# A change to a kernel

A Trainium2 kernel in Tile. Each change is traced through the code before it is run; then its result is given, and at the end why.

## The inputs

From the reference program:

~~~python
D_MODEL = 1024
BATCH = 1
SEQ = 1024
DEPTH = 1
GRID_W = 64
CTX_LEN = 256
RET_HEADS = 4
RET_DK = 128
RET_DV = 128
RET_CHUNK = 128
GLA_HEADS = 4
GLA_DK = 64
GLA_DV = 128
GLA_RANK = 16
GLA_TAU = 16.0
GLA_CHUNK = 64
RET_WIDTH = RET_HEADS * RET_DV
GLA_WIDTH = GLA_HEADS * GLA_DV
D_MIX = RET_WIDTH + GLA_WIDTH
D_FF = 2816
N_MOD = 9
ROPE_BASE = 10000.0
EPS = 1e-6
IN_WIDTHS = (RET_HEADS * RET_DK, RET_HEADS * RET_DK, RET_WIDTH, RET_WIDTH,
             GLA_HEADS * GLA_DK, GLA_HEADS * GLA_DK, GLA_WIDTH, GLA_WIDTH, GLA_RANK, GLA_RANK)
IN_COLS = sum(IN_WIDTHS)
IN_SPLITS = tuple(int(v) for v in np.cumsum(IN_WIDTHS)[:-1])
kernel_name = "hybrid_retention_gla_macaron_dit"
~~~

The reference program's inputs, by name, type and shape:

~~~text
x: float32 [1, 1024, 1024]
c: float32 [1, 1024]
ctx: float32 [1, 256, 1024]
c_ctx: float32 [1024]
ada_w: float32 [1, 1024, 9216]
ada_b: float32 [1, 9216]
norm1_w: float32 [1, 1024]
ffn1_w1: float32 [1, 1024, 2816]
ffn1_w3: float32 [1, 1024, 2816]
ffn1_w2: float32 [1, 2816, 1024]
norm2_w: float32 [1, 1024]
w_in: float32 [1, 1024, 3616]
ret_decay_f: float32 [1, 4]
ret_decay_b: float32 [1, 4]
ret_norm_w: float32 [1, 512]
gla_gate_w_f: float32 [1, 16, 256]
gla_gate_b_f: float32 [1, 256]
gla_gate_w_b: float32 [1, 16, 256]
gla_gate_b_b: float32 [1, 256]
gla_norm_w: float32 [1, 512]
w_out: float32 [1, 1024, 1024]
norm3_w: float32 [1, 1024]
ffn2_w1: float32 [1, 1024, 2816]
ffn2_w3: float32 [1, 1024, 2816]
ffn2_w2: float32 [1, 2816, 1024]
final_norm_w: float32 [1024]
~~~

## The kernel

This version passes the check below. Parts that the changes do not touch are left out, as marked.

~~~python
from contextlib import ExitStack
import numpy as np
import concourse.bass as bass
import concourse.tile as tile
from concourse import mybir
from concourse._compat import with_exitstack
F32 = mybir.dt.float32
F32R = mybir.dt.float32r
AF = mybir.ActivationFunctionType
ALU = mybir.AluOpType
PSUM = bass.MemoryType.PSUM
P = 128
D = 1024
KD = D // P
DFF = 2816
NF = DFF // P
LAT = 1024
CTX = 256
EPS = 1e-6
TGS = ((0, 512), (512, 512), (1024, 256))
ALLTG = (0, 1, 2)
LATTG = (0, 1)
class Trunk:
    def __init__(self, ctx, tc, I, out):
        self.tc, self.nc, self.I, self.out = tc, tc.nc, I, out
        self.ctx = ctx
        self.uid = 0
        self.cp = ctx.enter_context(tc.tile_pool(name="cp", bufs=1))
        self.hp = ctx.enter_context(tc.tile_pool(name="hp", bufs=1))
        self.mixd = self.nc.dram_tensor("mixd", (D, LAT), F32, kind="Internal").ap()
        self.xd = self.nc.dram_tensor("xd", (D, LAT), F32, kind="Internal").ap()
        for n, s in (("cgk", (256, CTX)), ("crk", (512, CTX)), ("cgv", (CTX, 512)), ("crv", (CTX, 512)), ("s0g", (4, P, P)),
                     ("s0r", (4, P, 2, P))):
            setattr(self, n, self.nc.dram_tensor(n, s, F32, kind="Internal").ap())
    def n(self, base):
        self.uid += 1
        return f"{base}_{self.uid}"
    def tile(self, pool, shape, dtype, tag, bufs=1):
        return pool.tile(shape, dtype, tag=tag, name=self.n(tag), bufs=bufs)
    def split(self, src, hi, lo, eng=None):
        nc = self.nc
        nc.scalar.activation(hi, src, AF.Copy)
        (eng or nc.vector).tensor_tensor(out=lo, in0=src, in1=hi.bitcast(F32), op=ALU.subtract)
    def load_w(self, src, pool=None, eng=None):
        nc = self.nc
        wc, nraw, nw = self.ring
        n = src.shape[1]
        raw = self.tile(self.wp, [P, wc], F32, "raw", nraw)[:, :n]
        hi = self.tile(pool or self.wp, [P, wc], F32R, "whi", 1 if pool else nw)[:, :n]
        lo = self.tile(pool or self.wp, [P, wc], F32R, "wlo", 1 if pool else nw)[:, :n]
        with self.tc.high_priority(offset=0 if eng else WPRI):
            nc.sync.dma_start(raw, src)
            self.split(raw, hi, lo, eng)
        return hi, lo
    def mm3(self, ps, wa, xa, start, stop):
        nc = self.nc
        nc.tensor.matmul(ps, wa[0], xa[0], start=start, stop=False)
        nc.tensor.matmul(ps, wa[0], xa[1], start=False, stop=False)
        nc.tensor.matmul(ps, wa[1], xa[0], start=False, stop=stop)
    def consts(self):
        nc, I, cp = self.nc, self.I, self.cp
        self.ones = self.tile(cp, [P, P], F32, "ones")
        nc.vector.memset(self.ones, 1.0)
        self.mhalf = self.tile(cp, [P, 8], F32, "mhalf")
        nc.vector.memset(self.mhalf, -0.5)
        self.ident = self.tile(cp, [P, P], F32, "ident")
        nc.sync.dma_start(self.ident, I["ident"])
        self.cols = self.tile(cp, [P, I["cols"].shape[1]], F32, "cols")
        nc.sync.dma_start(self.cols, I["cols"])
    def cond(self):
        self.mod = [self.tile(self.cp, [P, 72], F32, "modl"), self.tile(self.cp, [P, 40], F32, "modc")]
        self.cs = [self.cond_row("c"), self.cond_row("c_ctx")]
    def cond_row(self, name):
        nc = self.nc
        t = self.tile(self.dp, [P, D], F32, "cond" + name)
        nc.sync.dma_start(t[0:1], self.I[name])
        for o in (0, 512):
            ps = self.psA()
            nc.tensor.matmul(ps, self.ones[0:1, :], t[0:1, o:o + 512], start=True, stop=True)
            nc.scalar.activation(t[:, o:o + 512], ps, AF.Silu)
        return t
    def mod_col(self, j, ctxs, pool=None):
        nc = self.nc
        hs = []
        for o in (0, 512):
            t = self.tile(pool, [P, 512], F32, "ada", 4) if pool and o else self.tile(self.dp, [P, 512], F32, "ada", 3)
            nc.sync.dma_start(t, self.I["adaT"][j, :, o:o + 512])
            hs.append(t)
        w = {1: "norm1_w", 4: "norm2_w", 7: "norm3_w"}.get(j // 8)
        for s in ctxs:
            m = self.mod[s][:, j:j + 1]
            for i, t in enumerate(hs):
                junk = self.tile(self.dp, [P, 512], mybir.dt.bfloat16, "junk", 1)
                nc.vector.tensor_tensor_reduce(out=junk, in0=t, in1=self.cs[s][:, 512 * i:512 * i + 512], scale=1.0,
                                               scalar=m if i else self.col("ada_b")[:, j:j + 1],
                                               op0=ALU.mult, op1=ALU.add, accum_out=m)
            if w:
                nc.vector.tensor_scalar(out=m, in0=m, scalar1=1.0, scalar2=self.col(w)[:, j % 8:j % 8 + 1],
                                        op0=ALU.add, op1=ALU.mult)
            elif j // 8 in (2, 8):
                nc.vector.tensor_scalar(out=m, in0=m, scalar1=0.5, scalar2=None, op0=ALU.mult)
    def mcol(self, m, s=0):
        return self.mod[s][:, 8 * m:8 * m + 8]
    def col(self, name):
        o, n = COLS[name]
        return self.cols[:, o:o + n]
    def scr(self, pool, tag, bufs=2):
        if self.small:
            return self.tile(pool, [P, CTX], F32, {"nacc": "ghi2", "nrb": "ghi2"}.get(tag, "glo2"), 2)
        return self.tile(pool, [P, 512], F32, tag, bufs)
    def rstd(self, xk, n, pool, eng=None, one=False):
        nc = self.nc
        nb = n // P
        acc = self.scr(pool, "nacc", 1)
        for k in range(KD):
            if k == 0:
                nc.scalar.activation(acc[:, :n], xk[k], AF.Square)
            else:
                sq = self.scr(pool, "nsq")
                nc.scalar.activation(sq[:, :n], xk[k], AF.Square)
                (eng or nc.vector).tensor_tensor(out=acc[:, :n], in0=acc[:, :n], in1=sq[:, :n], op=ALU.add)
        ps = self.psN()
        for b in range(nb):
            nc.tensor.matmul(ps[:, b:b + 1], acc[:, b * P:(b + 1) * P], self.ones[:, 0:1], start=True, stop=True)
        r = self.tile(pool, [P, 8], F32, "nr", 2)
        nc.vector.tensor_scalar(out=r[:, :nb], in0=ps[:, :nb], scalar1=1.0 / D, scalar2=EPS, op0=ALU.mult, op1=ALU.add)
        nc.gpsimd.tensor_tensor(out=r[:, :nb], in0=r[:, :nb], in1=self.mhalf[:, :nb], op=ALU.pow)
        pr = ps if one else self.psN()
        for b in range(nb):
            dg = self.tile(pool, [P, P], F32, "ndiag", 1 if self.small else 2)
            nc.vector.tensor_scalar(out=dg, in0=self.ident, scalar1=r[:, b:b + 1], scalar2=None, op0=ALU.mult)
            nc.tensor.matmul(pr[:, b * P:(b + 1) * P], self.ones, dg, start=True, stop=True)
        rb = self.scr(pool, "nrb")
        nc.scalar.copy(rb[:, :n], pr[:, :n])
        return rb[:, :n]
    def norm_k(self, tg, k, a, b, rb, pool):
        nc = self.nc
        n = TGS[tg][1]
        t = self.scr(pool, "nt")[:, :n]
        hi, lo = self.h[tg][k]
        nc.vector.scalar_tensor_tensor(out=t, in0=self.x[tg][k], scalar=a[:, k:k + 1], in1=rb, op0=ALU.mult, op1=ALU.mult)
        nc.scalar.activation(hi, t, AF.Identity, bias=b[:, k:k + 1])
        nc.vector.scalar_tensor_tensor(out=lo, in0=t, scalar=b[:, k:k + 1], in1=hi.bitcast(F32), op0=ALU.add,
                                       op1=ALU.subtract)
    def norm_mod(self, tg, a, b, pool):
        rb = self.rstd(self.x[tg], TGS[tg][1], pool)
        for k in range(KD):
            self.norm_k(tg, k, a, b, rb, pool)
    def alloc_h(self, tgs, pool):
        for tg in tgs:
            n = TGS[tg][1]
            self.h[tg] = [(self.tile(pool, [P, n], F32R, f"hh{tg}{k}"), self.tile(pool, [P, n], F32R, f"hl{tg}{k}"))
                          for k in range(KD)]
    def ffn(self, w1, w3, w2, gates, tgs, last, pool, ws, first, between=None, done=None, after=None, prep=None):
        nc, I = self.nc, self.I
        g = {}
        def s1(ps, tg):
            n = TGS[tg][1]
            s = self.tile(pool, [P, 512], F32, "silu", 3)
            nc.scalar.activation(s[:, :n], ps[:, :n], AF.Silu)
            return s
        def s3(ps, s, f, tg):
            n = TGS[tg][1]
            nc.vector.tensor_tensor(out=s[:, :n], in0=s[:, :n], in1=ps[:, :n], op=ALU.mult)
            hi = self.tile(pool, [P, n], F32R, f"ghi{tg}", 2)
            lo = self.tile(pool, [P, n], F32R, f"glo{tg}", 2)
            self.split(s[:, :n], hi, lo)
            g[f, tg] = (hi, lo)
        def Y(fs, order, after=None):
            w = [self.load_w(I[w2][f]) for f in fs]
            for tg, o, n in order:
                for m in range(KD):
                    ps = self.psB()
                    for i, f in enumerate(fs):
                        self.mm3(ps[:, :n], [t[:, m * P:(m + 1) * P] for t in w[i]], [t[:, o:o + n] for t in g[f, tg]],
                                 i == 0, i == len(fs) - 1)
                    x = self.x[tg][m][:, o:o + n]
                    nc.vector.scalar_tensor_tensor(out=x, in0=ps[:, :n], scalar=gates[int(tg == 2)][:, m:m + 1],
                                                   in1=x, op0=ALU.mult, op1=ALU.add)
                if after:
                    after(tg, o, n)
        def H(w, tg):
            ps = self.psB() if tg == 2 else self.psA()
            self.proj(w, tg, ps)
            return ps
        def pair(f, tgs):
            w = self.load_w(I[w1][f])
            ss = {tg: s1(H(w, tg), tg) for tg in tgs}
            w = self.load_w(I[w3][f])
            for tg in tgs:
                s3(H(w, tg), ss[tg], f, tg)
        rng = lambda tgs: [(tg, 0, TGS[tg][1]) for tg in tgs]
        def first_k(pss, ids, tg, k):
            for i in ids:
                self.mm3(pss[i], self.wslice(ws[i], k), self.h[tg][k], k == 0, k == KD - 1)
        for tg in first:
            pss = [self.psB() if tg else self.psA() for _ in range(4)]
            late = 3 if prep and tg == 0 else 0
            if prep:
                prep(tg, -1)
# ... lines 201 to 206 left out
                        first_k(pss, range(2, 4), tg, kk)
            for f in range(2):
                s3(pss[2 * f + 1], s1(pss[2 * f], tg), f, tg)
        prev, cur = (0, 1), first
        for f in range(2, NF, 2):
            w = self.load_w(I[w1][f])
            ss = {tg: s1(H(w, tg), tg) for tg in cur}
            if f > 2 and prev:
                Y(prev, rng(cur))
            w = self.load_w(I[w3][f])
            for tg in cur:
                s3(H(w, tg), ss[tg], f, tg)
            if between:
                between(f)
            if f == 2:
                Y(prev, rng(cur))
            pair(f + 1, cur)
            prev = (f, f + 1)
            if f == 2 and cur != tgs:
                rest = [tg for tg in tgs if tg not in cur]
                Y(prev, rng(cur))
                for q in ((0, 1), (2, 3)):
                    for e in q:
                        pair(e, rest)
                    Y(q, rng(rest))
                prev, cur = None, tgs
        if done:
            done()
        Y(prev, last, after)
    def first_w(self, w1, w3, pool, eng=None):
        I = self.I
        return [self.load_w(I[n][f], pool if (n, f) == (w3, 1) else None, eng) for f in range(2) for n in (w1, w3)]
    def load_x(self, pools, tgs, ks=tuple(range(KD))):
        nc, I = self.nc, self.I
        for tg in tgs:
            o, n = TGS[tg]
            self.x.setdefault(tg, [])
            for k in ks:
                t = self.tile(pools[tg], [P, n], F32, f"x{tg}{k}")
                src = I["xT"][k * P:(k + 1) * P, o:o + n] if tg < 2 else I["ctxT"][k * P:(k + 1) * P, :]
                nc.sync.dma_start(t, src)
                self.x[tg].append(t)
    def pe_order(self):
        return self.tc.manual_schedule(engines={mybir.EngineType.PE})
    def lg_setup(self):
        nc, I, cp = self.nc, self.I, self.cp2
        x = self.tile(cp, [P, 8], F32, "lgx")
        nc.sync.dma_start(x, I["decay"].broadcast_to([P, 8]))
        e = self.tile(cp, [P, 8], F32, "lge")
        nc.vector.memset(e, float(np.e))
        u = self.tile(cp, [P, 8], F32, "lgu")
        nc.vector.tensor_scalar(out=u, in0=x, scalar1=-1.0, scalar2=None, op0=ALU.mult)
        nc.vector.tensor_tensor(out=u, in0=u, in1=x, op=ALU.min)
        nc.gpsimd.tensor_tensor(out=u, in0=e, in1=u, op=ALU.pow)
        t = self.tile(cp, [P, 8], F32, "lgt")
        nc.vector.tensor_scalar(out=t, in0=u, scalar1=2.0, scalar2=None, op0=ALU.add)
# ... lines 263 to 274 left out
        for i, (nm, s, pos) in enumerate((("f", 0, 2), ("f0", 0, 3), ("b", 4, 0), ("b1", 4, 1))):
            t = self.tile(cp, [P, 4], F32, "kd" + nm)
# ... lines 277 to 280 left out
        self.cdec = self.tile(cp, [P, 8], F32, "cdec")
        nc.scalar.activation(self.cdec, x, AF.Exp, scale=float(P))
    def mix_setup(self):
        nc, I, cp = self.nc, self.I, self.cp2
        self.tab = self.tile(cp, [P, POSC + 4], F32, "tab")
        nc.sync.dma_start(self.tab, I["tab"])
        self.lg_setup()
        self.wg = self.tile(cp, [64, 4 * P], F32, "wg")
# ... lines 289 to 293 left out
        self.p89Tc = self.tile(cp, [32, CTX], F32, "p89Tc")
        self.p89T = {}
    def masks(self, pool):
        nc = self.nc
        self.msk = {}
        for i, h in enumerate((2, 4, 8, 16)):
            t = self.tile(pool, [P, P], F32, "mskf", 1)
            nc.sync.dma_start(t, self.I["lvlmask"][i])
            m = self.tile(pool, [P, P], mybir.dt.uint8, f"msk{h}")
# ... lines 303 to 305 left out
        for h in (1, 2, 4, 8, 16):
            self.zq[h] = [self.tile(pool, [P, 512], F32, f"z{n}{h}") for n in "qk"]
            for t in self.zq[h]:
                nc.gpsimd.memset(t, 0.0)
    def wslice(self, w, k):
        return [t[:, k * P:(k + 1) * P] for t in w]
    def proj(self, w, tg, ps, ks=tuple(range(KD))):
        n = TGS[tg][1]
        for k in ks:
            self.mm3(ps[:, :n], self.wslice(w, k), self.h[tg][k], k == ks[0], k == ks[-1])
    def load_v(self, pr, gla, tgs):
        if gla and pr == 0 and tgs == (2,):
            src, per, width = self.I["wgv0c"], 3, 288
        elif gla and pr == 0:
            src, per, width = self.I["wgv0"], 4, 288
        else:
            src, per, width = (self.I["wgv1"] if gla else self.I["wrv"][pr]), 4, 256
        ws = [self.load_w(src[i]) for i in range(src.shape[0])]
        return lambda k: [t[:, (k % per) * width:(k % per + 1) * width] for t in ws[k // per]], width
    def proj_v(self, pr, gla, tgs, vt, pool, dst=None):
        nc = self.nc
        wk, width = self.load_v(pr, gla, tgs)
        for tg in tgs:
            n = TGS[tg][1]
            if width > 256:
                pT = self.psB()
            for c in range(n // P):
                ps = self.psA()
                for k in range(KD):
                    hh = [t[:, c * P:(c + 1) * P] for t in self.h[tg][k]]
                    self.mm3(ps[:, :width], hh, wk(k), k == 0, k == KD - 1)
                if dst is None:
                    nc.scalar.copy(vt[:, 4 * tg + c, :], ps[:, :256])
                else:
                    t = self.tile(pool, [P, 512], F32, "silu", 3)[:, :256]
                    nc.scalar.copy(t, ps[:, :256])
                    nc.sync.dma_start(dst[c * P:(c + 1) * P, pr * 256:(pr + 1) * 256], t)
                if width > 256:
                    r = self.tile(pool, [P, 32], F32, "p89", 2)
                    nc.scalar.copy(r, ps[:, 256:288])
                    nc.tensor.transpose(pT[:32, c * P:(c + 1) * P], r, self.ident)
            if width > 256:
                if tg == 2:
                    nc.scalar.copy(self.p89Tc, pT[:32, :n])
                else:
                    if tg == 0:
                        t = self.tile(pool, [64, n], F32, "p89T", 1)
                    self.p89T[tg] = t[32 * tg:32 * tg + 32]
                    nc.scalar.copy(self.p89T[tg], pT[:32, :n])
    def psA(self):
        return self.tile(self.pp, [P, 512], F32, "psa", 4)
    def psB(self):
        return self.tile(self.pp, [P, 512], F32, "psb", 4)
    def dup(self, dst, src, u, n):
        nc = self.nc
        s = src[64 * u:64 * u + 64, :n]
        nc.sync.dma_start(dst[0:64, :n], s)
        nc.sync.dma_start(dst[64:128, :n], s)
    def gates(self, h, p89T, n, pool, step, X, wo=0):
        nc = self.nc
        zp = self.psB()
        nc.tensor.matmul(zp[:, :n], self.wg[wo:wo + 32, h * P:(h + 1) * P], p89T, start=True, stop=True)
        bias = self.col("gla_b")[:, h:h + 1]
        a, gm = self.t2(pool), self.t2(pool)
        nc.scalar.activation(a[:, :n], zp[:, :n], AF.Abs, bias=bias)
        nc.vector.tensor_scalar(out=gm[:, :n], in0=zp[:, :n], scalar1=bias, scalar2=0.0, op0=ALU.add, op1=ALU.min)
        nc.scalar.activation(a[:, :n], a[:, :n], AF.Exp, scale=-1.0)
        nc.scalar.activation(a[:, :n], a[:, :n], AF.Ln, bias=1.0)
        nc.vector.tensor_tensor(out=gm[:, :n], in0=gm[:, :n], in1=a[:, :n], op=ALU.subtract)
        for o in range(0, n, P):
            nc.vector.tensor_tensor_scan(X[:, o:o + P], self.ones, gm[:, o:o + P], X[:, o - 1:o] if o % step else 0.0,
                                         ALU.mult, ALU.add)
        return gm
    def ctx_gla(self, h, pool):
# ... lines 380 to 386 left out
        X, E = self.t2(pool)[:, :n], self.t2(pool)[:, :n]
        gm = self.gates(h, self.p89Tc, n, pool, CTX, X)
        T = self.tile(pool, [P, 1], F32, "cT", 2)
        nc.vector.tensor_scalar(out=T, in0=X[:, n - 1:n], scalar1=1.0 / 16, scalar2=None, op0=ALU.mult)
        nc.vector.tensor_tensor(out=X[64:128], in0=X[64:128], in1=gm[64:128, :n], op=ALU.subtract)
        nc.scalar.activation(E[0:64], X[0:64], AF.Exp, bias=T[0:64], scale=-1.0 / 16)
        nc.scalar.activation(E[64:128], X[64:128], AF.Exp, scale=1.0 / 16)
        nc.vector.tensor_tensor(out=E, in0=E, in1=kd, op=ALU.mult)
        pt = self.psB()
        for c in range(2):
            nc.tensor.transpose(pt[:, c * P:(c + 1) * P], E[:, c * P:(c + 1) * P], self.ident)
        kt = self.t2(pool)
        nc.scalar.copy(kt[:, :n], pt[:, :n])
        ps = self.psB()
        for c in range(2):
            nc.tensor.matmul(ps[:, :P], kt[:, c * P:(c + 1) * P], vt[:, c, :], start=c == 0, stop=c == 1)
        s0 = self.t2(pool)
        nc.scalar.copy(s0[:, :P], ps[:, :P])
        nc.sync.dma_start(self.s0g[h], s0[:, :P])
    def ctx_ret(self, h, pool):
# ... lines 407 to 409 left out
        nc.sync.dma_start(vt, self.crv[:, h * P:(h + 1) * P].rearrange("(c p) e -> p c e", p=P))
        pt = self.psB()
        for c in range(2):
            nc.tensor.transpose(pt[:, c * P:(c + 1) * P], kc[:, c * P:(c + 1) * P], self.ident)
        kt = self.t2(pool)
        nc.scalar.copy(kt[:, :CTX], pt[:, :CTX])
        vd = self.t2(pool).rearrange("p (c d e) -> p c d e", c=2, d=2)
        for c in range(2):
            for d, cols in enumerate((("f0", "f"), ("b", "b1"))):
                nc.vector.tensor_scalar(out=vd[:, c, d, :], in0=vt[:, c, :], scalar1=self.kd[cols[c]][:, h:h + 1],
                                        scalar2=None, op0=ALU.mult)
        ps = self.psB()
        for c in range(2):
            nc.tensor.matmul(ps[:, :2 * P], kt[:, c * P:(c + 1) * P], vd[:, c], start=c == 0, stop=c == 1)
        s0 = self.t2(pool)
        nc.scalar.copy(s0[:, :2 * P], ps[:, :2 * P])
        nc.sync.dma_start(self.s0r[h], s0[:, :2 * P].rearrange("p (d e) -> p d e", d=2))
    def ctx_k(self, pool):
        nc, I = self.nc, self.I
        def feat(src, dst):
            w = self.load_w(src)
            ps = self.psB()
            self.proj(w, 2, ps)
            t = self.tile(pool, [P, 512], F32, "silu", 3)
            nc.scalar.copy(t[:, :CTX], ps[:, :CTX])
            nc.sync.dma_start(dst, t[:, :CTX])
        for pr in range(2):
# ... lines 437 to 439 left out
    def ctx_v(self, pool):
        for pr in range(2):
            self.proj_v(pr, True, (2,), None, pool, self.cgv)
        for pr in range(2):
            self.proj_v(pr, False, (2,), None, pool, self.crv)
    def t2(self, pool):
        return self.tile(pool, [P, 512], F32, "t2", NT2)
    def gate_proj(self, wsrc, pool):
        nc = self.nc
        w = self.load_w(wsrc)
        out = []
        for tg in LATTG:
            ps = self.psA()
            self.proj(w, tg, ps)
            t = self.tile(pool, [P, 512], F32, "sg", 4)
            nc.scalar.activation(t, ps, AF.Silu)
            out.append(t)
        return out
    def finish(self, on, tg, wcol, sg, hb, pool):
# ... lines 459 to 462 left out
        if sg is None:
            t = self.tile(pool, [P, 512], F32, "qk", 8)
            nc.scalar.activation(t, pt, AF.Copy, scale=wcol)
            self.late[hb, tg] = t
        else:
            mx = self.t2(pool)
            nc.vector.scalar_tensor_tensor(out=mx, in0=pt, scalar=wcol, in1=sg[tg], op0=ALU.mult, op1=ALU.mult)
            nc.sync.dma_start(self.mixd[hb * P:(hb + 1) * P, tg * 512:(tg + 1) * 512], mx)
    def pow_half(self, r, ss, scale):
        nc = self.nc
        n = r.shape[1]
        nc.vector.tensor_scalar(out=r, in0=ss, scalar1=scale, scalar2=EPS, op0=ALU.mult, op1=ALU.add)
        nc.gpsimd.tensor_tensor(out=r, in0=r, in1=self.mhalf[:, :n], op=ALU.pow)
    def gla_proj_pair(self, pr, pool):
        nc, I = self.nc, self.I
        vt = self.tile(pool, [P, 8, 256], F32, "vt", 2)
        self.proj_v(pr, True, LATTG, vt, pool)
        qk = []
        for nm in ("wgq", "wgk"):
            w = self.load_w(I[nm][pr])
            for tg in LATTG:
                ps = self.psA()
                self.proj(w, tg, ps)
                t = self.tile(pool, [P, 512], F32, "qk", 8)
# ... lines 487 to 489 left out
    def ret_proj(self, h, pool):
        nc, I = self.nc, self.I
        out = {}
        ws = [self.load_w(I[nm][h]) for nm in ("wrq", "wrk")]
        for tg in LATTG:
            rope = self.tile(pool, [P, 2, 512], F32, "rope", 1)
            nc.sync.dma_start(rope, I["rope"][:, :, tg * 512:(tg + 1) * 512])
            for i in range(2):
                ps = self.psA()
                self.proj(ws[i], tg, ps)
                raw = self.tile(pool, [P, 512], F32, "rq", 1)
                nc.scalar.activation(raw, ps, AF.Copy, scale=1.0 if i else float(P) ** -0.5)
                sw = self.tile(pool, [P, 512], F32, "rs", 1)
                for a in range(4):
                    nc.sync.dma_start(sw[32 * a:32 * a + 32], raw[32 * (a ^ 1):32 * (a ^ 1) + 32])
                t = self.tile(pool, [P, 512], F32, "qk", 8)
# ... lines 506 to 510 left out
    def gla_gates(self, h, tg, pool):
        nc = self.nc
        L = self.tile(pool, [P, 512], F32, "L", 2)
# ... lines 514 to 520 left out
        nc.scalar.activation(a, a, AF.Exp, scale=-1.0)
# ... lines 522 to 528 left out
        nc.scalar.activation(g, g, AF.Exp, scale=1.0 / 16)
        nc.scalar.activation(L[:, :508], L[:, :508], AF.Exp, scale=1.0 / 16)
        return g, L
    def gla_mix(self, h, vt, qp, kp, sg, pool):
# ... lines 533 to 536 left out
        A, B, g, L, sc, big = {}, {}, {}, {}, {}, {}
        us = slice(64 * u, 64 * u + 64)
        for tg in LATTG:
            A[tg], B[tg] = self.tile(pool, [P, 512], F32, f"A{tg}"), self.tile(pool, [P, 512], F32, f"B{tg}")
# ... lines 541 to 543 left out
        for hs in (1, 2, 4, 8, 16, 32, 64):
            blk = lambda t: t.rearrange("p (n t) -> p n t", t=2 * hs)
            lo, hi = slice(0, hs), slice(hs, 2 * hs)
            for tg in LATTG:
                a, bb = A[tg], B[tg]
                if hs <= 16:
# ... lines 550 to 565 left out
                    elif hs == 1:
                        sc[tg] = self.tile(pool, [P, 512], F32, "sc", 2)
# ... lines 568 to 578 left out
                else:
                    o = 512 - 1024 // hs
                    e = L[tg][:, o:o + 512 // hs]
                e = e.rearrange("p (n t) -> p n t", t=2)
                bc = lambda i: e[:, :, i:i + 1].to_broadcast([P, 256 // hs, hs])
                nc.vector.tensor_tensor(out=blk(a)[:, :, hi], in0=blk(a)[:, :, hi], in1=bc(0), op=ALU.mult)
                nc.gpsimd.tensor_tensor(out=blk(bb)[:, :, lo], in0=blk(bb)[:, :, lo], in1=bc(1), op=ALU.mult)
        S = self.tile(pool, [P, 16, P], F32, "S", 1)
        nc.sync.dma_start(S[f, 0, :], self.s0g[h, f, :])
        nc.sync.dma_start(S[b, 7, :], self.s0g[h, b, :])
        psU = []
        for tg in LATTG:
            nc.vector.copy_predicated(c3(sc[tg]), self.msk[16].unsqueeze(1).to_broadcast([P, 4, P]), c3(big[tg]))
            kh = self.t2(pool)
            nc.scalar.copy(kh[b], A[tg][b])
            nc.vector.tensor_copy(kh[f], B[tg][f])
            pt = self.psB()
            for c in range(4):
                nc.tensor.transpose(pt[:, c * P:(c + 1) * P], kh[:, c * P:(c + 1) * P], self.ident)
            kt = self.t2(pool)
            nc.scalar.copy(kt, pt)
            nc.scalar.copy(A[tg][b], B[tg][b])
            pu = self.psB()
            for c in range(4):
                nc.tensor.matmul(pu[:, c * P:(c + 1) * P], kt[:, c * P:(c + 1) * P],
                                 vt[:, 4 * tg + c, u * P:(u + 1) * P], start=True, stop=True)
            psU.append(pu)
        U = lambda sl, c: psU[c // 4][sl, (c % 4) * P:(c % 4 + 1) * P]
        eT = lambda sl, c: L[c // 4][sl, 504 + c % 4:505 + c % 4]
        for i in range(7):
            for sl, c, d in ((f, i, i + 1), (b, 7 - i, 6 - i)):
                nc.vector.scalar_tensor_tensor(out=S[sl, d, :], in0=S[sl, c, :], scalar=eT(sl, c),
                                               in1=U(sl, c), op0=ALU.mult, op1=ALU.add)
        for tg in LATTG:
            po = self.psB()
            with self.pe_order():
                for c in range(4):
                    s = slice(c * P, (c + 1) * P)
                    nc.tensor.matmul(po[:, s], sc[tg][:, s], vt[:, 4 * tg + c, u * P:(u + 1) * P], start=True, stop=False)
                    nc.tensor.matmul(po[:, s], A[tg][:, s], S[:, 4 * tg + c, :], start=False, stop=True)
            sq = self.t2(pool)
            nc.scalar.activation(sq, po, AF.Square)
            ss = self.tile(pool, [P, 4], F32, "ss", 2)
            nc.vector.tensor_reduce(out=ss, in_=c3(sq), axis=mybir.AxisListType.X, op=ALU.add)
            r = self.tile(pool, [P, 4], F32, "rr", 2)
            self.pow_half(r, ss, 1.0 / P)
            on = self.t2(pool)
            for c in range(4):
                s = slice(c * P, (c + 1) * P)
                nc.scalar.activation(on[:, s], po[:, s], AF.Copy, scale=r[:, c:c + 1])
            self.finish(on, tg, self.col("gla_norm_w")[:, h:h + 1], sg, 4 + h, pool)
    def ret_mix(self, h, vt, q, k, sg, pool):
        nc = self.nc
        u = h % 2
        tab = lambda i: self.tab[:, i * P:(i + 1) * P]
        dec = self.tile(pool, [P, 4, P], F32, "dec", 1)
        lf, lb = self.lg[:, h:h + 1], self.lg[:, 4 + h:5 + h]
        for i, l in ((0, lf), (1, lb), (2, lf), (3, lb)):
            nc.scalar.activation(dec[:, i, :], tab(i), AF.Exp, scale=l)
        nc.vector.tensor_tensor(out=dec[:, 0, :], in0=dec[:, 0, :], in1=tab(4), op=ALU.mult)
        nc.vector.tensor_tensor(out=dec[:, 1, :], in0=dec[:, 1, :], in1=tab(5), op=ALU.mult)
        nc.vector.tensor_tensor(out=dec[:, 0, :], in0=dec[:, 0, :], in1=dec[:, 1, :], op=ALU.add)
        S = self.tile(pool, [P, 16, P], F32, "S", 1).rearrange("p (d c) e -> p d c e", d=2)
# ... lines 642 to 644 left out
        for tg in LATTG:
            pt = self.psB()
            for c in range(4):
                nc.tensor.transpose(pt[:, c * P:(c + 1) * P], k[tg][:, c * P:(c + 1) * P], self.ident)
            t = self.t2(pool)
            nc.scalar.copy(t, pt)
            kt.append(t)
        for d, tg in ((0, 0), (1, 1), (0, 1), (1, 0)):
            vd = self.t2(pool)
            nc.vector.tensor_scalar(out=vd.rearrange("p (c t) -> p c t", t=P),
                                    in0=vt[:, 4 * tg:4 * tg + 4, u * P:(u + 1) * P],
                                    scalar1=self.kd["fb"[d]][:, h:h + 1], scalar2=None, op0=ALU.mult)
            pu = self.psB()
            for c in range(4):
                s = slice(c * P, (c + 1) * P)
                nc.tensor.matmul(pu[:, s], kt[tg][:, s], vd[:, s], start=True, stop=True)
            for c in (range(4) if d == 0 else range(3, -1, -1)):
                cc = 4 * tg + c
# ... lines 663 to 667 left out
        for tg in LATTG:
            c3 = lambda t: t.rearrange("p (c t) -> p c t", t=P)
            ps = self.psB()
            for c in range(4):
                s = slice(c * P, (c + 1) * P)
                nc.tensor.matmul(ps[:, s], k[tg][:, s], q[tg][:, s], start=True, stop=True)
            sc = self.t2(pool)
            nc.vector.tensor_tensor(out=c3(sc), in0=c3(ps), in1=dec[:, 0:1, :].to_broadcast([P, 4, P]), op=ALU.mult)
            qf = []
            for d in range(2):
                t = self.t2(pool)
                nc.vector.tensor_tensor(out=c3(t), in0=c3(q[tg]), in1=dec[:, 2 + d:3 + d, :].to_broadcast([P, 4, P]),
                                        op=ALU.mult)
                qf.append(t)
            po = self.psB()
            with self.pe_order():
                for c in range(4):
                    s = slice(c * P, (c + 1) * P)
                    nc.tensor.matmul(po[:, s], sc[:, s], vt[:, 4 * tg + c, u * P:(u + 1) * P], start=True, stop=False)
                    for d in range(2):
                        nc.tensor.matmul(po[:, s], qf[d][:, s], S[:, d, 4 * tg + c, :], start=False, stop=d == 1)
            st = self.tile(pool, [P, 4, 6], F32, "bst", 2)
            mv = self.tile(pool, [P, 4, 2], F32, "bmv", 2)
# ... lines 691 to 694 left out
            r = self.tile(pool, [P, 4], F32, "rr", 2)
            self.pow_half(r, mv[:, :, 1], 1.0)
            on = self.t2(pool)
            for c in range(4):
                s = slice(c * P, (c + 1) * P)
                nc.vector.tensor_scalar(out=on[:, s], in0=po[:, s], scalar1=mv[:, c, 0:1], scalar2=r[:, c:c + 1],
                                        op0=ALU.subtract, op1=ALU.mult)
            self.finish(on, tg, self.col("ret_norm_w")[:, h:h + 1], sg, h, pool)
    def lat_phase(self, pool):
        nc, I = self.nc, self.I
# ... lines 705 to 707 left out
        def gla_in(pr):
            gp[pr] = self.gla_proj_pair(pr, pool)
        def gla(h):
            sg = self.gate_proj(I["wgg"][h], pool)
            self.gla_mix(h, *gp[h // 2], sg, pool)
        def ret_in(pr):
            rv[pr] = self.tile(pool, [P, 8, 256], F32, "vt", 2)
            self.proj_v(pr, False, LATTG, rv[pr], pool)
        def ret(h, gate=True):
            q, k = self.ret_proj(h, pool)
            sg = self.gate_proj(I["wrg"][h], pool) if gate else None
            self.ret_mix(h, rv[h // 2], q, k, sg, pool)
# ... lines 720 to 736 left out
    def dump(self, tiles):
        for tg in LATTG:
            o, n = TGS[tg]
            for k in range(KD):
                self.nc.sync.dma_start(self.out[k * P:(k + 1) * P, o:o + n], tiles[tg][k])
    def mixed_in(self, pool):
        nc = self.nc
        for tg in LATTG:
            for k in KORD:
                if (k, tg) in self.late:
                    raw = self.late[k, tg]
                    nc.vector.tensor_tensor(out=raw, in0=raw, in1=self.late_sg[k][tg], op=ALU.mult)
                else:
                    raw = self.tile(self.wp, [P, self.ring[0]], F32, "raw", self.ring[1])[:, :512]
                    nc.sync.dma_start(raw, self.mixd[k * P:(k + 1) * P, tg * 512:(tg + 1) * 512])
                self.split(raw, *self.h[tg][k])
    def mixed_out(self, gcol, after):
        nc, I = self.nc, self.I
        for tg in LATTG:
            for m in range(KD):
                w = self.load_w(I["wo"][m])
                ps = self.psA()
                self.proj(w, tg, ps, KORD)
                x = self.x[tg][m]
                nc.vector.scalar_tensor_tensor(out=x, in0=ps, scalar=gcol[:, m:m + 1], in1=x, op0=ALU.mult, op1=ALU.add)
            after(tg)
    def final(self, tg, o, n, pool):
        nc = self.nc
        xs = [t[:, o:o + n] for t in self.x[tg]]
        rb = self.rstd(xs, n, pool)
        c = tg * 512 + o
        for k in range(KD):
            t = self.tile(pool, [P, 512], F32, "no", 8)
            nc.vector.scalar_tensor_tensor(out=t[:, :n], in0=xs[k], scalar=self.col("final_norm_w")[:, k:k + 1],
                                           in1=rb, op0=ALU.mult, op1=ALU.mult)
            nc.sync.dma_start(self.out[k * P:(k + 1) * P, c:c + n], t[:, :n])
    def run(self, stop=None):
        nc, tc = self.nc, self.tc
        S = {}
        def opn(name, side="left"):
            S[name] = tc.tile_pool(name=name, bufs=1, reuse_waits="tile", side=side)
            return S[name].__enter__()
        def cls(name):
            S[name].__exit__(None, None, None)
        self.small = False
        self.pp = self.ctx.enter_context(self.tc.tile_pool(name="pp", bufs=1, space=PSUM, reuse_waits="tile"))
        self.wp, self.ring = opn("wp"), (D, 3, 3)
        self.consts()
        self.x, self.h = {}, {}
        xp = opn("xp", "right")
        self.dp = opn("dp", "right")
        f1w = opn("f1w")
        I = self.I
        f1 = opn("f1")
        n1 = opn("n1")
        self.psN = self.psB
        self.cond()
        self.load_x((xp, xp, None), (0,))
        self.alloc_h((0, 1), self.hp)
        ws = []
        rb = {}
        def prep(tg, k):
            if k < 0:
                if tg == 0:
                    rb[0] = self.rstd(self.x[0], 512, n1)
                return
            if tg == 0:
                self.mod_col(8 + k, (0,), n1)
                self.mod_col(k, (0,), n1)
            self.norm_k(tg, k, self.mcol(1), self.mcol(0), rb[tg], n1)
            if tg == 0 and k < 3:
                for n, f in ((("w11", 0), ("w13", 0)), (("w11", 1),), (("w13", 1),))[k]:
                    ws.append(self.load_w(I[n][f], f1w if (n, f) == ("w13", 1) else None, nc.gpsimd))
            if tg == 0:
                self.load_x((xp, xp, None), (1,), (k,))
            if tg == 0 and k == KD - 1:
                rb[1] = self.rstd(self.x[1], 512, n1)
        todo = [(8 * m + k, (0,)) for m in (2,) for k in range(KD)]
        todo += [(8 * m + k, (1,)) for k in range(KD) for m in (1, 0)]
        todo += [(16 + k, (1,)) for k in range(KD)]
        todo += [(8 * m + k, (0, 1) if m < 5 else (0,)) for m in (4, 3, 5, 7, 6, 8) for k in range(KD)]
        todo.reverse()
        def between(f):
            for _ in range(32 if f == 2 else 6):
                if todo:
                    with tc.high_priority(offset=-LOWPRI):
                        self.mod_col(*todo.pop())
            if f == 2:
                cls("n1")
                self.hc = opn("hc")
                self.load_x((None, None, self.hc), (2,))
                self.alloc_h((2,), self.hc)
                self.small = True
                self.psN = self.psB
                self.norm_mod(2, self.mcol(1, 1), self.mcol(0, 1), f1)
                self.psN = self.psA
                self.small = False
        def done():
            cls("dp")
            self.n2 = opn("n2", "right")
        def after(tg, o, n):
            s = int(tg == 2)
            self.alloc_h((tg,), self.hc if s else self.hp)
            if tg == 1:
                self.ctx_k(f1)
            self.norm_mod(tg, self.mcol(4, s), self.mcol(3, s), self.n2)
            for k in range(KD if not s else 0):
                c = TGS[tg][0]
                nc.sync.dma_start(self.xd[k * P:(k + 1) * P, c:c + n], self.x[tg][k])
        last = [(2, 0, 256), (0, 0, 512), (1, 0, 512)]
        self.ffn("w11", "w13", "w12", [self.mcol(2, 0), self.mcol(2, 1)], ALLTG, last, f1, ws, LATTG, between, done,
                 after, prep)
        cls("n2"), cls("xp")
        self.cp2 = opn("cp2", "right")
        self.mix_setup()
# ... lines 852 to 859 left out
        self.wp, self.ring = opn("wp"), (D, 3, 3)
        xp = opn("xp")
        self.x = {}
        for tg in LATTG:
            o, n = TGS[tg]
            self.x[tg] = [self.tile(xp, [P, n], F32, f"x{tg}{k}") for k in range(KD)]
            for k in range(KD):
                nc.sync.dma_start(self.x[tg][k], self.xd[k * P:(k + 1) * P, o:o + n])
        n3 = opn("n3")
        self.psN = self.psB
        self.mixed_out(self.mcol(5), lambda tg: (self.alloc_h((tg,), self.hp),
                                                 self.norm_mod(tg, self.mcol(7), self.mcol(6), n3)))
        f2w = opn("f2w")
        ws = self.first_w("w21", "w23", f2w)
        f2 = opn("f2")
        self.psN = self.psA
        last = [(0, 0, 512), (1, 0, 256), (1, 256, 256)]
        self.ffn("w21", "w23", "w22", [self.mcol(8)], LATTG, last, f2, ws, LATTG,
                 after=lambda tg, o, n: self.final(tg, o, n, n3))
        cls("f2"), cls("f2w"), cls("n3"), cls("xp"), cls("wp")
NT2 = 5
POSC = 6 * P
WPRI = 200
LOWPRI = 600
KORD = (0, 4, 1, 5, 6, 7, 2, 3)
COLS = {}
_o = 0
for _n, _w in (("ada_b", 72), ("norm1_w", 8), ("norm2_w", 8), ("norm3_w", 8), ("final_norm_w", 8),
               ("ret_norm_w", 4), ("gla_norm_w", 4), ("gla_b", 4)):
    COLS[_n] = (_o, _w)
    _o += _w
@with_exitstack
def trunk(ctx, tc, I, out, stop=None):
    Trunk(ctx, tc, I, out).run(stop)
def layout(inputs):
    g = {k: np.ascontiguousarray(v) for k, v in inputs.items()}
    c = np.ascontiguousarray
    A = {}
    A["xT"] = c(g["x"][0].T)
    A["ctxT"] = c(g["ctx"][0].T)
    A["c"] = c(g["c"].reshape(1, D))
    A["c_ctx"] = c(g["c_ctx"].reshape(1, D))
    A["adaT"] = c(g["ada_w"][0].T).reshape(72, P, D)
    def cols(v):
        return v.reshape(-1, P).T
    bf, bb = (g[f"gla_gate_b_{d}"][0].reshape(4, 64) for d in "fb")
    g["gla_b"] = np.concatenate([bf, bb], axis=1)
    A["cols"] = c(np.concatenate([cols(g[n].reshape(-1)) for n in COLS], axis=1))
    for i in (1, 2):
        for j in (1, 3):
# ... lines 910 to 914 left out
    def chunks(m):
        return c(m.reshape(KD, P, -1, P).transpose(2, 1, 0, 3)).reshape(-1, P, D)
    for nm, i in (("wrq", 0), ("wrk", 1), ("wrg", 3), ("wgq", 4), ("wgk", 5), ("wgg", 7)):
        A[nm] = chunks(parts[i])
    def vpack(m, per):
        kk = -(-KD // per)
        m = m.reshape(KD, P, m.shape[1])
        m = np.concatenate([m, np.zeros((kk * per - KD,) + m.shape[1:], m.dtype)], axis=0)
        m = m.reshape(kk, per, P, -1).transpose(0, 2, 1, 3).reshape(kk, P, -1)
        return c(m)
# ... lines 925 to 931 left out
    j, i = np.arange(P)[:, None], np.arange(P)[None, :]
    full = np.ones((P, 1))
    A["tab"] = c(np.concatenate([np.maximum(i - j, 0), np.maximum(j - i, 0), full * (i + 1), full * (P - i),
                                 i >= j, j >= i, j, j + P, P - 1 - j, 2 * P - 1 - j], axis=1).astype(np.float32))
# ... lines 936 to 943 left out
    A["rope"] = c(np.stack([np.cos(ang), np.sin(ang) * sgn], axis=1).astype(np.float32))
    A["ident"] = np.eye(P, dtype=np.float32)
    return A
def kernel(**inputs):
    import concourse.bacc as bacc
    from concourse.bass_utils import run_bass_kernel_spmd
    nc = bacc.Bacc("TRN2", target_bir_lowering=False, num_devices=1)
    arrays = layout(inputs)
    I = {k: nc.dram_tensor(f"in_{k}", v.shape, F32, kind="ExternalInput").ap() for k, v in arrays.items()}
    out = nc.dram_tensor("out_xT", (D, LAT), F32, kind="ExternalOutput").ap()
    with tile.TileContext(nc) as tc:
        trunk(tc, I, out)
    r = run_bass_kernel_spmd(nc, [{f"in_{k}": v for k, v in arrays.items()}], core_ids=[0])
    return np.ascontiguousarray(r.results[0]["out_xT"].T).reshape(1, LAT, D)
~~~

## The check

Each version is built for the chip and then run in the instruction-level simulator with its race detector on. The run must end, and the outputs must be finite and agree with the reference within bounds. A version can fail by a data race, a semaphore race, a deadlock, NaN or inf, wrong values, a read of memory that it has not written, or a refusal by the build. The simulator fills memory that was never written with NaN and refuses most reads of bytes that still belong to an earlier tile. Tile gives a tile its slot at its first write; tiles of one tag take their slots in the order in which the code first writes them, while other ready work may be reordered; a deadlock over slots is found when the kernel is built.

## Change 1, to the kernel above

~~~diff
--- before.py
+++ after.py
@@ -57,27 +57,29 @@
         nc.tensor.matmul(ps, wa[0], xa[0], start=start, stop=False)
         nc.tensor.matmul(ps, wa[0], xa[1], start=False, stop=False)
         nc.tensor.matmul(ps, wa[1], xa[0], start=False, stop=stop)
-    def consts(self):
+    def consts(self, cond):
         nc, I, cp = self.nc, self.I, self.cp
         self.ones = self.tile(cp, [P, P], F32, "ones")
         nc.vector.memset(self.ones, 1.0)
         self.mhalf = self.tile(cp, [P, 8], F32, "mhalf")
         nc.vector.memset(self.mhalf, -0.5)
+        cond()
         self.ident = self.tile(cp, [P, P], F32, "ident")
         nc.sync.dma_start(self.ident, I["ident"])
         self.cols = self.tile(cp, [P, I["cols"].shape[1]], F32, "cols")
         nc.sync.dma_start(self.cols, I["cols"])
     def cond(self):
         self.mod = [self.tile(self.cp, [P, 72], F32, "modl"), self.tile(self.cp, [P, 40], F32, "modc")]
-        self.cs = [self.cond_row("c"), self.cond_row("c_ctx")]
-    def cond_row(self, name):
+        self.cs = [self.cond_row("c")]
+    def cond_row(self, name, ps_=None):
         nc = self.nc
         t = self.tile(self.dp, [P, D], F32, "cond" + name)
         nc.sync.dma_start(t[0:1], self.I[name])
+        nc.scalar.activation(t[0:1], t[0:1], AF.Silu)
         for o in (0, 512):
-            ps = self.psA()
+            ps = (ps_ or self.psA)()
             nc.tensor.matmul(ps, self.ones[0:1, :], t[0:1, o:o + 512], start=True, stop=True)
-            nc.scalar.activation(t[:, o:o + 512], ps, AF.Silu)
+            nc.scalar.copy(t[:, o:o + 512], ps)
         return t
     def mod_col(self, j, ctxs, pool=None):
         nc = self.nc
@@ -133,12 +135,12 @@
         rb = self.scr(pool, "nrb")
         nc.scalar.copy(rb[:, :n], pr[:, :n])
         return rb[:, :n]
-    def norm_k(self, tg, k, a, b, rb, pool):
+    def norm_k(self, tg, k, a, b, rb, pool, eng=None):
         nc = self.nc
         n = TGS[tg][1]
         t = self.scr(pool, "nt")[:, :n]
         hi, lo = self.h[tg][k]
-        nc.vector.scalar_tensor_tensor(out=t, in0=self.x[tg][k], scalar=a[:, k:k + 1], in1=rb, op0=ALU.mult, op1=ALU.mult)
+        (eng or nc.vector).scalar_tensor_tensor(out=t, in0=self.x[tg][k], scalar=a[:, k:k + 1], in1=rb, op0=ALU.mult, op1=ALU.mult)
         nc.scalar.activation(hi, t, AF.Identity, bias=b[:, k:k + 1])
         nc.vector.scalar_tensor_tensor(out=lo, in0=t, scalar=b[:, k:k + 1], in1=hi.bitcast(F32), op0=ALU.add,
                                        op1=ALU.subtract)
@@ -781,16 +783,15 @@
         self.small = False
         self.pp = self.ctx.enter_context(self.tc.tile_pool(name="pp", bufs=1, space=PSUM, reuse_waits="tile"))
         self.wp, self.ring = opn("wp"), (D, 3, 3)
-        self.consts()
-        self.x, self.h = {}, {}
         xp = opn("xp", "right")
         self.dp = opn("dp", "right")
+        self.consts(lambda: self.cond())
+        self.x, self.h = {}, {}
         f1w = opn("f1w")
         I = self.I
         f1 = opn("f1")
         n1 = opn("n1")
         self.psN = self.psB
-        self.cond()
         self.load_x((xp, xp, None), (0,))
         self.alloc_h((0, 1), self.hp)
         ws = []
@@ -803,14 +804,15 @@
             if tg == 0:
                 self.mod_col(8 + k, (0,), n1)
                 self.mod_col(k, (0,), n1)
-            self.norm_k(tg, k, self.mcol(1), self.mcol(0), rb[tg], n1)
+            self.norm_k(tg, k, self.mcol(1), self.mcol(0), rb[tg], n1, nc.gpsimd if tg == 0 or k % 2 else None)
             if tg == 0 and k < 3:
                 for n, f in ((("w11", 0), ("w13", 0)), (("w11", 1),), (("w13", 1),))[k]:
                     ws.append(self.load_w(I[n][f], f1w if (n, f) == ("w13", 1) else None, nc.gpsimd))
             if tg == 0:
                 self.load_x((xp, xp, None), (1,), (k,))
             if tg == 0 and k == KD - 1:
-                rb[1] = self.rstd(self.x[1], 512, n1)
+                rb[1] = self.rstd(self.x[1], 512, n1, nc.gpsimd)
+                self.cs.append(self.cond_row("c_ctx", self.psB))
         todo = [(8 * m + k, (0,)) for m in (2,) for k in range(KD)]
         todo += [(8 * m + k, (1,)) for k in range(KD) for m in (1, 0)]
         todo += [(16 + k, (1,)) for k in range(KD)]
~~~

### Trace

1. Hunks in order.
 - `consts(self, cond)` calls `cond()` after `ones` and `mhalf` and before the `ident` and `cols` loads.
 - `cond` builds only the row for "c". `cond_row` takes a PSUM allocator, applies Silu in place on row 0 before the matmul, and evacuates with `nc.scalar.copy`. It touches tag "condc" or "condc_ctx", and "psa" or "psb".
 - `norm_k` gains `eng` for its first instruction, touching "nt", `x`, `a` and `rb`.
 - `run` opens `xp` and `dp` before `consts`, and the later `self.cond()` is gone.
 - `prep` passes `nc.gpsimd` to `norm_k` for tg 0 and for odd k of tg 1, and to `rstd` of `x[1]`. It then appends the "c_ctx" row using `psB`.

2. Does the early `cond()` use a name that is not set? It needs `self.cp` (from `__init__`), `self.dp` (`opn("dp", "right")` now precedes `self.consts(...)`), `self.pp` for `psA`, `self.ones` (memset above the call) and `self.I`. It reads neither `self.cols` nor `self.ident`. `self.x, self.h = {}, {}` now follows, but nothing in `consts` or `cond_row` touches them, and `load_x` and `alloc_h` still come after it. Every name is bound.

3. `cond_row("c")` by hand. `t` is [128, 1024] fp32. The DMA writes row 0, all 1024 columns. `nc.scalar.activation(t[0:1], t[0:1], AF.Silu)` reads exactly those bytes and writes them back at the same addresses. At o=0 the matmul contracts K=1: `ones[0:1, :]` is [1,128] and the moving operand is `t[0:1, 0:512]`, so the output is [128,512] fp32, one 2 KiB bank. The copy then writes `t[:, 0:512]`, row 0 included. At o=512 the matmul reads `t[0:1, 512:1024]`, columns which the first copy did not write.
 Can the copy overwrite row 0 before the matmul has read it? It takes its input from the `ps` that this matmul produces, so the data dependence orders it. Can the matmul read row 0 before Silu finishes? Both are accesses to a tracked tile, and the framework derives that read-after-write from them. Rows 1 to 127 are never read before the copies fill them.

4. Are the values unchanged? Before, the row was broadcast and Silu followed. Now Silu comes first and a product with 1.0 broadcasts it. With K=1 there is one term per output, so every partition receives silu(c[j]) up to the rounding of an fp32 matmul. The old order put the raw c through the same matmul. `cs` holds the same quantity, so `mod_col` sees the same operand.

5. Is `self.cs[1]` read before it exists? In `prep`, the calls are `self.mod_col(8 + k, (0,), n1)` and `self.mod_col(k, (0,), n1)`, which index `cs[0]` only. `cs[1]` is indexed only by the `todo` entries with 1 in `ctxs`, popped in `between(f)`, first at f=2. That follows the whole `for tg in first` loop in `ffn`. The append is under `if tg == 0 and k == KD - 1`, beside `rb[1] = ...`. Part of the calling loop is left out (lines 201 to 206). However, `norm_k(1, ...)` needs `rb[tg]` with tg=1, so the branch must already be taken before tg 1, and the append goes with it.
 Would a second passage append twice? That would leave index 1 correct anyway. `self.mod[1]` is still allocated in `cond`, before use.

6. PSUM slots: "psa" has 4 and "psb" 4, all 8 banks. The "c" row takes two "psa" slots and both are released by its copies. `pss` for tg 0 then takes four "psa" slots and holds them past `prep(0, 7)`. That is why a "c_ctx" row on "psa" inside `prep` would be suspect, since all four would be held until k=7 is accumulated. The call passes `self.psB`, and `ps = (ps_ or self.psA)()` uses it.
 "psb" write order, with `psN = psB`: `rstd(x[0])` takes `ps` and `pr` (1, 2); `rstd(x[1])` takes 3, 4; the "c_ctx" row takes two more after 1, 2 have been read; tg 1's `pss` takes four. The two new ones wait only on `rstd(x[0])` readers, which depend on nothing in tg 1. The four of `pss` wait on the readers in `rstd(x[1])` and on the copies of the row. The row waits on its own DMA, its Silu and `ones`. None needs tg 1's matmuls, so no cycle appears. The matmuls of tg 0's k=7 that may stand later in code need `h[0][7]`, and that does not depend on the row.

7. SBUF slots. "condc_ctx" is its own tag in `dp`, [128,1024] fp32, with one buffer. It existed before in the same pool, so `dp` does not grow. `dp` stays open until `done()` runs `cls("dp")`, after the `between` calls. `xp` still opens before `dp` on the right side, so the stack order of closing is the same. Their relation to the left pools does not change either, because `wp` is still opened before `f1w`, `f1` and `n1`.

8. `norm_k` on GpSimd. For tg 0 and k=0, `out=t` is an "nt" tile in SBUF, `in0=self.x[0][0]` is SBUF, `a[:, 0:1]` is a column of `mod[0]` in `cp`, and `rb` is "nrb". `rb` is the SBUF copy of `pr`, not `pr` itself. The Trainium skill, on its PSUM page, says GpSimd can never access PSUM, and no operand here is there. All are fp32 and 128 partitions wide, and the two operations are multiplies. The skill does not name `scalar_tensor_tensor` as a GpSimd instruction or exclude it, so a small doubt over the build remains.
 Trips: tg 0, k=0..7 all on GpSimd; tg 1, k=0 Vector, k=1 GpSimd, ..., k=7 GpSimd. `nc.gpsimd if tg == 0 or k % 2 else None` parses as the conditional on the whole `or`.

9. Neighbours of the new GpSimd instruction. "nt" has two slots, now written by both engines in turn. The third user waits for the release by the Identity activation and the `lo` instruction of the first. Those are ordinary tracked reads, made on ACT and Vector, and neither waits on the third user. `a[:, k]` is written by the Vector instructions of `mod_col(8 + k)`, which precede `norm_k` in code, so this write now crosses engines and is tracked. The GpSimd work nearby (`pow` in `rstd`, the `load_w` subtracts, the `acc` adds) goes per partition. The skill's GPSIMD page warns that consecutive Pool instructions are no barrier between Q7 cores, but it concerns partitions owned by a different core. Here every chained read stays on its own partitions.

10. `rstd(self.x[1], 512, n1, nc.gpsimd)`: `acc` and `sq` are SBUF "nacc" and "nsq", added by `tensor_tensor`, the same form as the `split` of `load_w`. `x[1][0..7]` are all loaded by then, since `self.load_x(..., (1,), (k,))` for k=7 stands just above. "nacc" has one slot, whose previous tile was finished by the matmuls of `rstd(x[0])`. "nrb" has two slots, for `rb[0]` and `rb[1]`. The PSUM scaling in `rstd` stays on `nc.vector`, so GpSimd gains no PSUM operand.

11. Weighing. No race, missing write, stale slot or value change follows from the printed lines. The riskiest new access is the late "c_ctx" row while tg 0 holds all of "psa". It is closed by `self.cond_row("c_ctx", self.psB)` and by its place before the first `between`. The remaining doubt is whether the builder accepts the three-operand form on GpSimd. The forecast is that the version passes.

Verdict before the run: it passes the check (chance of passing: 85 in 100).

### Result

The version was refused by the build.

~~~text
ValueError: I-217: Engine Pool is invalid for TensorScalarPtr instruction. Must be DVE. A scalar_tensor_tensor runs only on the Vector engine (DVE), and the compiler refuses the program. Use nc.vector.scalar_tensor_tensor
  line 849, in run: self.ffn("w11", "w13", "w12", [self.mcol(2, 0), self.mcol(2, 1)], ALLTG, last, f1, ws, LATTG, between, done,
  line 205, in ffn: prep(tg, k)
  line 807, in prep: self.norm_k(tg, k, self.mcol(1), self.mcol(0), rb[tg], n1, nc.gpsimd if tg == 0 or k % 2 else None)
  line 143, in norm_k: (eng or nc.vector).scalar_tensor_tensor(out=t, in0=self.x[tg][k], scalar=a[:, k:k + 1], in1=rb, op0=ALU.mult, op1=ALU.mult)
~~~

## Trying a fix

The build refuses a `scalar_tensor_tensor` placed on Pool: the instruction, `TensorScalarPtr`, must be on DVE. Steps 8 and 11 left this open as a doubt. Line 849 enters `ffn`, line 205 calls `prep`, line 807 passes `nc.gpsimd` to `norm_k`, and line 143 issues the form through `(eng or nc.vector)`. The first call, tg 0 with k=0, already selects Pool; 12 of the 16 calls from `prep` would. The change's rewrite of line 143 set it off. A repair must form `x*a*rb` on Pool with an accepted instruction. Two `tensor_tensor` multiplies do so, with the column of `a` broadcast as `gla_mix` does for its Pool multiply. Dropping `eng` at line 807 would also build, but would undo the move. `rstd` and `split` already use `tensor_tensor` for `eng`.

~~~diff
--- before.py
+++ after.py
@@ -141,5 +141,9 @@
         t = self.scr(pool, "nt")[:, :n]
         hi, lo = self.h[tg][k]
-        (eng or nc.vector).scalar_tensor_tensor(out=t, in0=self.x[tg][k], scalar=a[:, k:k + 1], in1=rb, op0=ALU.mult, op1=ALU.mult)
+        if eng:
+            eng.tensor_tensor(out=t, in0=self.x[tg][k], in1=a[:, k:k + 1].to_broadcast([P, n]), op=ALU.mult)
+            eng.tensor_tensor(out=t, in0=t, in1=rb, op=ALU.mult)
+        else:
+            nc.vector.scalar_tensor_tensor(out=t, in0=self.x[tg][k], scalar=a[:, k:k + 1], in1=rb, op0=ALU.mult, op1=ALU.mult)
         nc.scalar.activation(hi, t, AF.Identity, bias=b[:, k:k + 1])
         nc.vector.scalar_tensor_tensor(out=lo, in0=t, scalar=b[:, k:k + 1], in1=hi.bitcast(F32), op0=ALU.add,
~~~

Every Pool call of `norm_k` now issues two `tensor_tensor` multiplies, a form the passing kernel already runs there, also in place and with a broadcast input. The product keeps its order, so values stay. No tile is added; "nt" keeps its two slots, and the second multiply reads only its own partitions. The remaining risks are the two-dimensional `to_broadcast` and a slot or ordering fault in the moved `cond_row` that the refusal hid. Both look small. Chance of passing: 88 in 100.

The patched version passed the check.

The patch cures the fault: the `norm_k` multiplies selected for GpSimd stay there, as two `tensor_tensor` instructions, and the build and simulator accept them. The only order it adds is that of the second multiply after the first, through `t`; it gives up the one-instruction form on those trips. The try's "12 of the 16 calls" and "The first call, tg 0 with k=0" rest on left-out lines 201 to 206 and are only likely. The patched version was not run on a chip.

## Why change 1 failed

The deciding rule pairs an instruction with an engine, and it comes from the build's message, which names no memory space, shape or dtype, so legal operands could not save the call. Before the change, `norm_k` named `nc.vector` outright, which protected the line. The other printed `nc.gpsimd` uses, `tensor_tensor` and `memset`, are different instructions that the builder accepts there.

On a chip. The build refuses this version, so no program exists and nothing reaches a chip.

The trace in hindsight. Step 8 went wrong in its weighing. It checked memory, dtype and partition count, then left "a small doubt over the build". The PSUM rule was the only rule on engine access that it tested, and legal operands stood in for a legal instruction. Step 11 then ranked this doubt below the "c_ctx" row and forecast a pass.

The printed kernel gave a warning. Every printed `scalar_tensor_tensor` in it is on `nc.vector`. The engine parameter that existed already, in `split` and `rstd`, switches only a `tensor_tensor`. The change was the first to send a `scalar_tensor_tensor` to GpSimd, for any call from `prep` with tg 0 and for odd k of tg 1. That pattern was a hint and no proof; the rule itself comes from the build's message. Step 10 compared its own GpSimd add with the `split` form and found a match; the same comparison in step 8 would have found none.

The build stopped before the conclusions on slots and values could be run. The patched version keeps the early `cond()`, the late "c_ctx" row and the GpSimd adds, and its pass agrees with steps 5, 6 and 10.

To carry over. When a change moves an instruction to another engine, check that the engine accepts that very instruction, apart from whether its operands are legal there. A `tensor_tensor` accepted on GpSimd says nothing for `scalar_tensor_tensor`, which the builder allows only on Vector.
